# A change to a kernel

A Trainium2 kernel in Tile. Each change is traced through the code before it is run; then its result is given, and at the end why.

## The inputs

From the reference program:

~~~python
D_MODEL = 1024
BATCH = 1
SEQ = 1024
DEPTH = 1
CTX_LEN = 256
GRID_W = 64
D_MIX = D_MODEL
D_ATTN = D_MIX // 2
D_CONV = D_MIX - D_ATTN
HEAD_DIM = 64
N_Q_HEADS = D_ATTN // HEAD_DIM
N_KV_HEADS = 2
GROUP = N_Q_HEADS // N_KV_HEADS
ROPE_AXIS_DIM = HEAD_DIM // 2
ROPE_THETA = 10000.0
Q_BLOCK = 128
CONV_WIDTH = 31
CONV_PAD = (CONV_WIDTH - 1) // 2
EPS = 1e-6
Q_LO, Q_HI = 0, D_ATTN
K_LO, K_HI = Q_HI, Q_HI + N_KV_HEADS * HEAD_DIM
V_LO, V_HI = K_HI, K_HI + N_KV_HEADS * HEAD_DIM
ZA_LO, ZA_HI = V_HI, V_HI + D_ATTN
GLU_LO, GLU_HI = ZA_HI, ZA_HI + 2 * D_CONV
ZC_LO, ZC_HI = GLU_HI, GLU_HI + D_CONV
D_IN = ZC_HI
kernel_name = "hybrid_gqa_conformer_prefix_dit_layer"
_drawn_inputs = setup_inputs
def setup_inputs(seed: int = 0) -> dict:
    key = jax.random.key(seed)
    ks = jax.random.split(key, 20)
    nrm = jax.random.normal
    f32 = jnp.float32
    return {
        "x": nrm(ks[0], (BATCH, SEQ, D_MODEL), f32),
        "c": nrm(ks[1], (BATCH, D_MODEL), f32),
        "ctx": nrm(ks[2], (BATCH, CTX_LEN, D_MODEL), f32),
        "c_ctx": nrm(ks[3], (D_MODEL,), f32),
        "w_mod": nrm(ks[4], (DEPTH, D_MODEL, 3 * D_MODEL), f32) * D_MODEL ** -0.5,
        "b_mod": nrm(ks[5], (DEPTH, 3 * D_MODEL), f32) * 0.02,
        "norm_w": 1.0 + 0.05 * nrm(ks[6], (DEPTH, D_MODEL), f32),
        "w_in": nrm(ks[7], (DEPTH, D_MODEL, D_IN), f32) * D_MODEL ** -0.5,
        "q_norm_w": 1.0 + 0.05 * nrm(ks[8], (DEPTH, HEAD_DIM), f32),
        "k_norm_w": 1.0 + 0.05 * nrm(ks[9], (DEPTH, HEAD_DIM), f32),
        "conv_w": nrm(ks[10], (DEPTH, CONV_WIDTH, D_CONV), f32) * CONV_WIDTH ** -0.5,
        "conv_b": nrm(ks[11], (DEPTH, D_CONV), f32) * 0.02,
        "conv_ln_w": 1.0 + 0.05 * nrm(ks[12], (DEPTH, D_CONV), f32),
        "conv_ln_b": nrm(ks[13], (DEPTH, D_CONV), f32) * 0.02,
        "w_pw": nrm(ks[14], (DEPTH, D_CONV, D_CONV), f32) * D_CONV ** -0.5,
        "b_pw": nrm(ks[15], (DEPTH, D_CONV), f32) * 0.02,
        "w_out": nrm(ks[16], (DEPTH, D_MIX, D_MODEL), f32) * D_MIX ** -0.5,
    }
def setup_inputs(seed=0):
    import zlib
    import numpy as np
    out = dict(_drawn_inputs(seed))
    spreads = {}
    factors = {'ctx': 6.54,
     'b_mod': 3.93,
     'norm_w': 3.327,
     'q_norm_w': 8.0,
     'k_norm_w': 8.0,
     'conv_b': 8.0,
     'conv_ln_w': 4.802,
     'conv_ln_b': 8.0,
     'b_pw': 8.0}
    for name, (base, spread) in spreads.items():
        noise = np.random.default_rng([zlib.crc32(name.encode()), seed]).standard_normal(out[name].shape)
        drawn = base * np.exp(spread * noise) if base else spread * noise
        out[name] = __import__('jax').numpy.asarray(drawn.astype(out[name].dtype))
    for name, factor in factors.items():
        out[name] = (out[name] * factor).astype(out[name].dtype)
    return out
~~~

## The kernel

This version passes the check below. Parts that the changes do not touch are left out, as marked.

~~~python
from contextlib import ExitStack
import numpy as np
import concourse.bass as bass
import concourse.tile as tile
from concourse import mybir
from concourse.masks import make_identity
F32 = mybir.dt.float32
F32R = mybir.dt.float32r
BF16 = mybir.dt.bfloat16
AF = mybir.ActivationFunctionType
ALU = mybir.AluOpType
AX = mybir.AxisListType
PSUM = bass.MemoryType.PSUM
DRAM = bass.MemoryType.DRAM
P = 128
D = 1024
S = 1024
CTX = 256
NK = 8
DH = 64
KEYS = S + CTX
NKT = KEYS // P
CW = 31
PAD = (CW - 1) // 2
EPS = 1e-6
Q0, K0, ZA0, A0, G0, ZC0 = 0, 512, 768, 1280, 1792, 2304
ORDER = {
    "qa00": 0.0, "qb00": 1.04, "ma00": 2.04, "mb00": 2.2, "ex00": 3.76, "qa01": 3.85, "qb01": 4.53,
    "ma01": 4.67, "qa10": 4.92, "mb01": 5.68, "ex01": 6.68, "ma10": 7.84, "qb10": 7.85, "tr00": 9.04,
    "hi00": 9.12, "mb10": 9.25, "qa11": 10.61, "tr01": 10.82, "lo00": 11.28, "ex10": 11.29,
    "ra01": 11.91, "ma11": 11.95, "qb11": 12.11, "mb11": 12.21, "tr02": 12.52, "ra02": 12.61, "tr03": 12.72,
    "ex11": 13.94, "tr04": 14.13, "hi01": 14.29, "ra03": 15.32, "hi02": 15.33, "rz0": 15.73,
    "lo01": 16.12, "hi04": 16.52, "tr10": 16.57, "lo04": 16.94, "hi10": 17.07, "lo10": 17.18, "tr11": 17.88,
    "tr12": 18.15, "lo02": 18.2, "ra11": 18.85, "ra12": 19.38, "hi11": 19.67, "tr13": 19.76, "pv00": 19.87,
    "hi12": 19.92, "pv01": 19.97, "gs0": 19.98, "tr14": 20.25, "hi03": 20.45, "ra13": 20.56, "lo03": 21.12,
    "hi14": 22.35, "lo14": 23.44, "pv02": 23.58, "pv03": 24.18, "lo11": 25.13, "pv04": 25.21, "ol0": 25.34,
    "lo12": 25.5, "ad0": 26.34, "hi13": 26.94, "pv10": 27.39, "pv11": 27.57, "lo13": 28.72, "rz1": 29.84,
    "pv12": 30.43, "pv13": 30.65, "gs1": 30.74, "pv14": 31.13, "ol1": 32.16, "gt": 32.99, "ad1": 33.15, "mu": 33.33,
    "mh": 35.48, "ml": 36.74,
}
PERIOD = 13.4
ORDER0 = "qa00"
QTAG = {1: "acc", 2: "t", 3: "acc"}
QP = (-2.0, -1.99), (3.9, 3.91), (7.09, 7.19)
QN = 1.32, 7.57, 8.5
QS = 6.0, 11.0, 13.45
QT = 4.0
TAP, AHEAD = 1.33, 3.0
NPT = 0, 0, 5, 5
MODE = "DRRRD"
TAIL = 15 * PERIOD
CLOSE = 14
LN = 21.19, 23.45, 23.51, 27.61, 30.37, 30.38
SILU = 24.23
FIN = [], [(0, 0)], [(0, 1)], [(0, 2), (0, 3), (0, 4)]
OA = 23.31, 25.5, 31.35
WP = 8
WPS = 7.0
MODF = 3
TLO = ['dp', 'pp', 'pp', 'dd', 'dd', 'dd', 'pd', 'dd']
START = (
    "L0 X0 L1 Q0 C0 W0 X1 Q1 L2 Y D0 Q2 R2 R0 L3 L4 Q3 R3 S0 | R1 C1 P00 P10 U00 W1 Q5 D1 M00 Q6 Q7 Q4 U10 R5 R4 R6 "
    "P20 R7 C2 M10 T3 P01 P11 V D2 U01 M01 P21 U11 C3 L5 M11 T4 D3 U20 C4 T5 U21 M21 M20 D4 L6 P30 U30 M30 C5 S1 "
    "P31 D5 T6 U31 L7 M31 P40 P50 U40 P41 M40 U41 C6 T7 D6 U50 M41 C7 P60 P51 D7 U51 U60 M50 P61 U61 M60 M51 P70 "
    "U70 P71 M61 U71 M70 M71"
)
class Layer:
    def __init__(self, ctx, tc, a):
        self.tc, self.nc, self.a = tc, tc.nc, a
        pool = lambda name, **kw: ctx.enter_context(tc.tile_pool(name=name, **kw))
        self.cst = pool("cst", bufs=1)
        self.big = pool("big", bufs=34)
        self.e5 = pool("e5", bufs=4)
        self.wk = pool("wk", bufs=8)
        self.sm = pool("sm", bufs=6)
        self.dram = pool("dram", bufs=1, space=DRAM)
        self.conv_queue, self.tap_queue = [], []
        self.t_pe = self.t_dve = 0.0
    def b4(self, shape, name, dt=F32):
        return self.big.tile(shape, dt, tag="b", name=name)
    def w2(self, shape, name, dt=F32):
        return self.wk.tile(shape, dt, tag="w", name=name)
    def small(self, shape, name, tag, bufs=4):
        return self.sm.tile(shape, F32, tag=tag, name=name, bufs=bufs)
    def bank(self, tag, name, dt=F32):
        raise NotImplementedError
    def split(self, hi, lo, src, hi_on="act", lo_on="dve"):
        nc = self.nc
        if hi_on == "act":
            nc.scalar.activation(hi, src, AF.Copy)
        else:
            (nc.gpsimd if hi_on == "pool" else nc.vector).tensor_copy(out=hi, in_=src)
        eng = nc.gpsimd if lo_on[0] == "p" else nc.vector
        eng.tensor_sub(out=lo, in0=src, in1=hi.bitcast(F32))
    def rstd(self, out, ss, scale):
        nc = self.nc
        n = out.shape[1]
        nc.vector.tensor_scalar(out=out, in0=ss, scalar1=scale, scalar2=EPS, op0=ALU.mult, op1=ALU.add)
        nc.gpsimd.tensor_tensor(out=out, in0=out, in1=self.mhalf[:, 0:n], op=ALU.pow)
    def pace(self, pe, dve):
        self.t_pe += pe
        for _ in range(round(pe / 5)):
            if self.tap_queue:
                self.tap_queue.pop(0)[1]()
        while self.conv_queue and self.t_dve + TAP <= self.t_pe + AHEAD:
            self.conv_queue.pop(0)()
            self.t_dve += TAP
        self.t_dve = max(self.t_dve, self.t_pe) + dve
    def setup(self):
        nc, a, cst = self.nc, self.a, self.cst
        row = lambda ap, n: ap.rearrange("o (r f) -> (o r) f", f=P)[0:n]
        crow = self.w2([16, P], "crow")
        brow = self.w2([40, P], "brow")
        nc.sync.dma_start(out=crow[0:8], in_=row(a["c"], 8))
        nc.scalar.dma_start(out=crow[8:16], in_=a["c_ctx"].rearrange("(r f) -> r f", f=P))
        nc.scalar.dma_start(out=brow[0:16], in_=row(a["b_mod"], 16))
        nc.scalar.dma_start(out=brow[16:24], in_=row(a["norm_w"], 8))
        for i, n in enumerate(("conv_b", "conv_ln_w", "conv_ln_b", "b_pw")):
            nc.scalar.dma_start(out=brow[24 + 4 * i:28 + 4 * i], in_=row(a[n], 4))
        self.ident = ident = cst.tile([P, P], F32, name="ident")
        make_identity(nc, ident)
        self.identr = cst.tile([P, P], F32R, name="identr")
        nc.vector.tensor_copy(out=self.identr, in_=ident)
        self.mhalf = cst.tile([P, 16], F32, name="mhalf")
        nc.gpsimd.memset(self.mhalf, -0.5)
        self.ones = cst.tile([P, P], F32, name="ones")
        nc.gpsimd.memset(self.ones, 1.0)
        pc = self.bank("t", "pc")
        nc.tensor.transpose(out=pc[:, 0:16], in_=crow, identity=ident[0:16, 0:16])
        self.sc = sc = cst.tile([P, 16], F32, name="sc")
        nc.scalar.activation(sc, pc[:, 0:16], AF.Silu)
        self.chl = chl = cst.tile([P, NK, 4], F32R, name="chl")
        cv = chl.rearrange("p k (s w) -> p w s k", w=2)
        scv = sc.rearrange("p (s k) -> p s k", s=2)
        nc.vector.tensor_copy(out=cv[:, 0], in_=scv)
        nc.vector.tensor_sub(out=cv[:, 1], in0=scv, in1=cv[:, 0].bitcast(F32))
        pb = self.bank("t", "pb")
        nc.tensor.transpose(out=pb[:, 0:40], in_=brow, identity=ident[0:40, 0:40])
        self.bcol = bcol = cst.tile([P, 24], F32, name="bcol")
        nc.vector.tensor_copy(out=bcol[:, 0:8], in_=pb[:, 0:8])
        nc.vector.tensor_scalar(out=bcol[:, 8:16], in0=pb[:, 8:16], scalar1=1.0, scalar2=None, op0=ALU.add)
        nc.vector.tensor_copy(out=bcol[:, 16:24], in_=pb[:, 16:24])
        self.vcol = cst.tile([P, 16], F32, name="vcol")
        nc.vector.tensor_copy(out=self.vcol, in_=pb[:, 24:40])
        self.modc = cst.tile([P, NK, 4], F32, name="modc")
    def tap_rows(self):
        self.cwrow = self.w2([CW, 512], "cwrow")
        self.nc.sync.dma_start(out=self.cwrow, in_=self.a["conv_w"].rearrange("o w c -> (o w) c"))
    def taps(self):
        nc = self.nc
        pw = self.bank("t", "pcw")
        for b in range(4):
            nc.tensor.transpose(out=pw[:, b * 32:b * 32 + CW], in_=self.cwrow[:, b * P:(b + 1) * P],
                                identity=self.ident[0:CW, 0:CW])
        self.cw = self.cst.tile([P, 4, 32], F32, name="cw")
        nc.vector.tensor_copy(out=self.cw[:, :, 0:CW],
                              in_=pw[:, 0:128].rearrange("p (b w) -> p b w", w=32)[:, :, 0:CW])
    def tables(self):
        nc, a, cst = self.nc, self.a, self.cst
        wq = cst.tile([P, DH], F32, name="wq")
        self.wkn = wk = cst.tile([P, DH], F32, name="wkn")
        nc.sync.dma_start(out=wq, in_=a["q_norm_w"].partition_broadcast(P))
        nc.sync.dma_start(out=wk, in_=a["k_norm_w"].partition_broadcast(P))
        cs = self.b4([P, 2, 8, DH], "cs")
        nc.sync.dma_start(out=cs, in_=a["rope"].rearrange("s (t p) d -> p s t d", p=P))
        nc.vector.tensor_scalar(out=wq, in0=wq, scalar1=1.0 / 8.0, scalar2=None, op0=ALU.mult)
        self.tq = self.b4([P, 2, 8, DH], "tq")
        self.tk = self.b4([P, 2, 8, DH], "tk")
        for t, w in ((self.tk, wk), (self.tq, wq)):
            nc.gpsimd.tensor_mul(out=t.rearrange("p s t d -> p (s t) d"), in0=cs.rearrange("p s t d -> p (s t) d"),
                                 in1=w.unsqueeze(1).broadcast_to([P, 16, DH]))
    def w_stage(self, src, cols, name, h):
        st = self.b4([P, 4, 256], f"{name}s{h}")
        o = 0
        for c0, w in cols:
            self.nc.sync.dma_start(out=st[:, :, o:o + w],
                                   in_=src[h * 512:(h + 1) * 512, c0:c0 + w].rearrange("(k p) n -> p k n", p=P))
            o += w
        return st
    def w_split(self, st, name, shape=(P, 4, 256), **on):
        hi = self.b4(list(shape), f"{name}h", F32R)
        lo = self.b4(list(shape), f"{name}l", F32R)
        self.split(hi, lo, st, **on)
        return hi, lo
    def load_w(self, src, cols, name, **on):
        hl = []
        for h in range(2):
            st = self.w_stage(src, cols, name, h)
            hl.append(self.w_split(st, f"{name}{h}", **on))
        return [x[0] for x in hl], [x[1] for x in hl]
    def mod_load(self, j):
        nc = self.nc
        wm = self.a["w_mod"][0]
        cols = [(j * P, P), (D + j * P, P)]
        if j >= MODF:
            self.wms[j] = [self.w_stage(wm, cols, f"wm{j}", h) for h in range(2)]
            return
        self.wms[j] = []
        for h in range(2):
            st = self.e5.tile([P, 4, 256], F32, tag="e", name=f"wm{j}{h}")
            for i, (c0, w) in enumerate(cols):
                nc.sync.dma_start(out=st[:, :, i * P:(i + 1) * P],
                                  in_=wm[h * 512:(h + 1) * 512, c0:c0 + w].rearrange("(k p) n -> p k n", p=P))
            self.wms[j].append(st)
    def mod_split(self, j):
        hl = [self.w_split(st, f"wm{j}{h}", lo_on=TLO[j][h]) for h, st in enumerate(self.wms[j])]
        self.wms[j] = [x[0] for x in hl], [x[1] for x in hl]
    def mod_mm(self, j):
        nc = self.nc
        parts = j >= MODF
        n = 4 if parts else 2
        self.rows = rows = self.bank("m", f"mrow{j}")
        ws = self.wms.pop(j)
        scv = self.sc.rearrange("p (s k) -> p s k", s=2)
        for k in range(NK):
            for i, w in enumerate(ws if parts else (ws,)):
                nc.tensor.matmul(rows[0:n, 0:256], lhsT=self.chl[:, k, :] if parts else scv[:, :, k],
                                 rhs=w[k // 4][:, k % 4, :], start=k == 0 and i == 0,
                                 stop=k == NK - 1 and (i == 1 or not parts))
    def mod_cols(self, j):
        nc = self.nc
        parts = j >= MODF
        n = 4 if parts else 2
        rs = self.w2([4, 256], f"mrs{j}")
        nc.vector.tensor_copy(out=rs[0:n], in_=self.rows[0:n, 0:256])
        mc = self.bank("m", f"mcol{j}")
        for i in range(2):
            nc.tensor.transpose(out=mc[:, n * i:n * i + n], in_=rs[0:n, i * P:(i + 1) * P],
                                identity=self.ident[0:n, 0:n])
        if parts:
            mt = self.small([P, 4], f"mt{j}", "mt", 2)
            nc.vector.tensor_reduce(out=mt, in_=mc[:, 0:8].rearrange("p (a w) -> p a w", w=2), axis=AX.X, op=ALU.add)
        else:
            mt = mc
        c = self.bcol
# ... lines 236 to 239 left out
    def gate(self):
        nc, a = self.nc, self.a
        acc = self.b4([P, D], "gacc")
        ws = []
        def load(k):
            ws.append(self.b4([P, D], f"wg{k}"))
            nc.sync.dma_start(out=ws[k], in_=a["w_mod"][0, k * P:(k + 1) * P, 2 * D:3 * D])
        def add(k):
            if k == 0:
                nc.vector.tensor_scalar(out=acc, in0=ws[k], scalar1=self.sc[:, 0:1], scalar2=None, op0=ALU.mult)
            else:
                nc.vector.scalar_tensor_tensor(out=acc, in0=ws[k], scalar=self.sc[:, k:k + 1], in1=acc, op0=ALU.mult,
                                               op1=ALU.add)
        def total():
            self.gb = self.b4([P, D], "gb")
            nc.sync.dma_start(out=self.gb, in_=a["b_mod"][:, 2 * D:3 * D].partition_broadcast(P))
            for h in range(2):
                ps = self.bank("t", f"gps{h}")
                sl = slice(h * 512, (h + 1) * 512)
                nc.tensor.matmul(ps, lhsT=self.ones, rhs=acc[:, sl], start=True, stop=True)
                nc.vector.tensor_add(out=self.gb[:, sl], in0=ps, in1=self.gb[:, sl])
        return [lambda k=k: (load(k), add(k)) for k in range(NK)] + [total]
    def load_tokens(self, src, n, name):
        xs = []
        for t in range(n):
            x = self.b4([P, D], f"{name}{t}")
            self.nc.sync.dma_start(out=x, in_=src[t * P:(t + 1) * P, :])
            xs.append(x)
        return xs
    def norm_stats(self, x):
        junk = self.wk.tile([P, D], BF16, tag="w", name="junk")
        ss = self.small([P, 1], "ss", "ss")
        self.nc.scalar.activation(junk, x, AF.Square, accum_out=ss)
        r = self.small([P, 1], "rs", "rs")
        self.rstd(r, ss, 1.0 / D)
        return r
    def norm_tokens(self, xs):
        for x in xs:
            r = self.norm_stats(x)
            self.nc.vector.tensor_scalar(out=x, in0=x, scalar1=r, scalar2=None, op0=ALU.mult)
        return xs
    def turn_x(self, j, h):
        self.tp[j, h] = tp = self.bank("t", f"xt{j}{h}")
        for i in range(4):
            self.nc.tensor.transpose(out=tp[:, i * P:(i + 1) * P], in_=self.xs[h * 4 + i][:, j * P:(j + 1) * P],
                                     identity=self.ident)
    def make_u(self, j, h):
        if h == 0:
            self.uh.append(self.b4([P, S], f"uh{j}", F32R))
            self.ul.append(self.b4([P, S], f"ul{j}", F32R))
        u = self.w2([P, 512], f"u{j}{h}")
        self.nc.scalar.activation(u, self.tp[j, h], AF.Identity, bias=self.modc[:, j, 0:1], scale=self.modc[:, j, 2:3])
        sl = slice(h * 512, (h + 1) * 512)
        self.split(self.uh[j][:, sl], self.ul[j][:, sl], u, hi_on="dve", lo_on=("dve", "pool")[h])
    def make_uctx(self):
        nc = self.nc
        xs = self.norm_tokens(self.load_tokens(self.a["ctx"][0], 2, "cx"))
        self.ch, self.cl = [], []
        for h in range(2):
            hi = self.b4([P, 4, CTX], f"uch{h}", F32R)
            lo = self.b4([P, 4, CTX], f"ucl{h}", F32R)
            for jj in range(2):
                tp = self.bank("t", f"ct{h}{jj}")
                u = self.w2([P, 2, CTX], f"uc{h}{jj}")
                for i in range(2):
                    j = h * 4 + jj * 2 + i
                    for t in range(2):
                        nc.tensor.transpose(out=tp[:, i * CTX + t * P:i * CTX + (t + 1) * P],
                                            in_=xs[t][:, j * P:(j + 1) * P], identity=self.ident)
                    nc.scalar.activation(u[:, i], tp[:, i * CTX:(i + 1) * CTX], AF.Identity,
                                         bias=self.modc[:, j, 1:2], scale=self.modc[:, j, 3:4])
                sl = slice(jj * 2, jj * 2 + 2)
                self.split(hi[:, sl], lo[:, sl], u, hi_on="dve")
            self.ch.append(hi)
            self.cl.append(lo)
    def mm_T(self, acc, w, c, k, first, last, halves=(0, 1)):
        nc = self.nc
        hs, ls = w
        wh, wl = hs[k // 4][:, k % 4, c:c + P], ls[k // 4][:, k % 4, c:c + P]
        steps = [(wh, self.uh), (wh, self.ul), (wl, self.uh)]
        for i, (ww, uu) in enumerate(steps):
            for h in halves:
                nc.tensor.matmul(acc[h], lhsT=ww, rhs=uu[k][:, h * 512:(h + 1) * 512],
                                 start=first and i == 0, stop=last and i == 2)
    def proj_T(self, w, c, name):
        acc = [self.bank("acc", f"{name}{h}") for h in range(2)]
        for k in range(NK):
            self.mm_T(acc, w, c, k, k == 0, k == NK - 1)
        return acc
    def proj_tok(self, w, g, name, ctx=False, tag="acc"):
        acc = self.bank(tag, name)
        for t in range(2):
            self.mm_tok(acc, w, g, t, ctx)
        return acc.rearrange("p (t n) -> p t n", t=2)
    def mm_tok(self, acc, w, g, t, ctx=False):
        hs, ls = w
        for k in range(NK):
            if ctx:
                uh, ul = (u[k // 4][:, k % 4, t * P:(t + 1) * P] for u in (self.ch, self.cl))
            else:
                sl = slice((2 * g + t) * P, (2 * g + t + 1) * P)
                uh, ul = self.uh[k][:, sl], self.ul[k][:, sl]
            wh, wl = hs[k // 4][:, k % 4, :], ls[k // 4][:, k % 4, :]
            for i, (x, y) in enumerate(((uh, wh), (uh, wl), (ul, wh))):
                self.nc.tensor.matmul(acc[:, t * 256:(t + 1) * 256], lhsT=x, rhs=y, start=k == 0 and i == 0,
                                      stop=k == NK - 1 and i == 2)
    def glu(self, b, pa, pg):
        nc = self.nc
        up = self.e5.tile([P, S + 2 * PAD], F32, tag="e", name=f"up{b}")
        nc.gpsimd.memset(up[:, 0:PAD], 0.0)
        nc.gpsimd.memset(up[:, S + PAD:S + 2 * PAD], 0.0)
        for h in range(2):
            sg = self.w2([P, 512], f"sg{b}{h}")
            nc.scalar.activation(sg, pg[h], AF.Sigmoid)
            nc.vector.tensor_mul(out=up[:, PAD + h * 512:PAD + (h + 1) * 512], in0=pa[h], in1=sg)
        st = {}
        npt = NPT[b]
        cw, bias = self.cw[:, b], self.vcol[:, b:1 + b]
        def tap2(w):
            if w == CW - npt:
                st["y2"] = self.b4([P, S], f"yz{b}")
            for o in (0, 512):
                y2 = st["y2"][:, o:o + 512]
                if w == CW - npt:
                    nc.scalar.activation(y2, up[:, w + o:w + o + 512], AF.Identity, scale=cw[:, w:w + 1], bias=bias)
                else:
                    t = self.w2([P, 512], f"ct{b}{w}{o}")
                    nc.scalar.activation(t, up[:, w + o:w + o + 512], AF.Copy, scale=cw[:, w:w + 1])
                    nc.gpsimd.tensor_add(out=y2, in0=y2, in1=t)
        def tap(w):
            if w == 0:
                while self.tap_queue and self.tap_queue[0][0] == b:
                    self.tap_queue.pop(0)[1]()
                st["y"] = self.py.tile([P, S], F32, tag="y", name=f"yp{b}") if b < 3 else self.b4([P, S], f"y{b}")
            y = out = st["y"]
            last = w == CW - npt - 1
            if last and b < 3:
                out = self.b4([P, S], f"y{b}")
            if w == 0 and npt == 0:
                nc.vector.tensor_scalar(out=y, in0=up[:, 0:S], scalar1=cw[:, 0:1], scalar2=bias, op0=ALU.mult,
                                        op1=ALU.add)
            else:
                nc.vector.scalar_tensor_tensor(out=out, in0=up[:, w:w + S], scalar=cw[:, w:w + 1],
                                               in1=y if w else st["y2"], op0=ALU.mult, op1=ALU.add)
            if last:
                self.y.append(out)
        for w in range(CW - npt, CW):
            self.tap_queue.append((b, lambda w=w: tap2(w)))
        for w in range(CW - npt):
            self.conv_queue.append(lambda w=w: tap(w))
    def silu_zc(self, b, acc):
        nc = self.nc
        z = self.b4([P, S], f"zc{b}")
        for h in range(2):
            nc.scalar.activation(z[:, h * 512:(h + 1) * 512], acc[h], AF.Silu)
        nc.sync.dma_start(out=self.zc_d[:, b, :], in_=z)
    def ln_stats(self, g, t):
        nc = self.nc
        if t == 0:
            self.ns[g] = self.e5.tile([P, 2, 512], F32, tag="e", name=f"n{g}")
        tp = self.bank("t", f"yt{g}{t}")
        for b in range(4):
            nc.tensor.transpose(out=tp[:, b * P:(b + 1) * P],
                                in_=self.y[b][:, (2 * g + t) * P:(2 * g + t + 1) * P], identity=self.ident)
        n = self.ns[g][:, t]
        nc.scalar.activation(n, tp, AF.Copy)
        st = self.small([P, 6], "bst", "bst")
# ... lines 407 to 410 left out
    def ln_norm(self, g):
        for t in range(2):
            n, mv = self.ns[g][:, t], self.mv[g, t]
            self.nc.vector.tensor_scalar(out=n, in0=n, scalar1=mv[:, 0:1], scalar2=mv[:, 2:3], op0=ALU.subtract,
                                         op1=ALU.mult)
    def ln_swish(self, g):
        nc = self.nc
        self.zcr[g] = self.b4([P, 4, 256], f"zcr{g}")
        nc.sync.dma_start(out=self.zcr[g], in_=self.zc_d[:, :, g * 256:(g + 1) * 256])
        sh = self.b4([P, 4, 256], f"sh{g}", F32R)
        sl = self.b4([P, 4, 256], f"sl{g}", F32R)
        for bb in range(2):
            tp = self.bank("t", f"nt{g}{bb}")
            s = self.w2([P, 2, 256], f"s{g}{bb}")
            for i in range(2):
# ... lines 426 to 433 left out
    def pointwise(self, g, wp):
        nc = self.nc
        sh, sl = self.s[g]
        hi = self.b4([P, 4, 256], f"mch{g}", F32R)
        lo = self.b4([P, 4, 256], f"mcl{g}", F32R)
        for ob in range(2):
# ... lines 440 to 442 left out
            for i in range(2):
                o = acc[:, i * 256:(i + 1) * 256]
                for kb in range(4):
                    wh, wl = hi_w[:, kb, i * P:(i + 1) * P], lo_w[:, kb, i * P:(i + 1) * P]
                    for q, (x, y) in enumerate(((wh, sh), (wh, sl), (wl, sh))):
                        nc.tensor.matmul(o, lhsT=x, rhs=y[:, kb, :], start=kb == 0 and q == 0,
                                         stop=kb == 3 and q == 2)
                b = 2 * ob + i
                nc.vector.scalar_tensor_tensor(out=m[:, i], in0=o, scalar=self.vcol[:, 12 + b:13 + b],
# ... lines 452 to 454 left out
    def norm_rope(self, ps, nh, g, table, name):
# ... lines 456 to 466 left out
        if table is None:
            for t in range(2):
                nc.vector.tensor_mul(out=out[:, t * nh:(t + 1) * nh], in0=pv[:, t],
                                     in1=self.wkn.unsqueeze(1).broadcast_to([P, nh, DH]))
        else:
            t1 = self.w2([P, 2, nh, DH], f"{name}t1")
            t2 = self.w2([P, 2, nh, DH], f"{name}t2")
            for i, t in enumerate((t1, t2)):
                nc.vector.tensor_mul(out=t, in0=pv, in1=table[:, i, 2 * g:2 * g + 2, :].unsqueeze(2)
                                     .broadcast_to([P, 2, nh, DH]))
# ... lines 477 to 481 left out
        nc.gpsimd.tensor_mul(out=out, in0=out, in1=r.unsqueeze(2).broadcast_to([P, n, DH]))
        return out
    def kv(self, g, ps, ctx=False):
        nc = self.nc
        kt0 = 2 * g
# ... lines 487 to 489 left out
        nc.vector.tensor_sub(out=vd[:, :, :, 1, :], in0=vs, in1=vd[:, :, :, 0, :].bitcast(F32))
        k = self.norm_rope(ps[:, :, 0:128], 2, g, None if ctx else self.tk, f"k{g}")
        kd = self.b4([P, 4, 2, 2, DH], f"kd{g}", F32R)
        kb = k.unsqueeze(2).broadcast_to([P, 4, 2, DH])
        nc.scalar.activation(kd[:, :, 0], kb, AF.Copy)
        nc.vector.tensor_sub(out=kd[:, :, 1], in0=kb, in1=kd[:, :, 0].bitcast(F32))
        for kvh in range(2):
            tp = self.bank("t", f"kt{g}{kvh}", F32R)
            for w in range(2):
                for t in range(2):
                    nc.tensor.transpose(out=tp[:, w * 256 + t * P:w * 256 + (t + 1) * P],
                                        in_=kd[:, 2 * t + kvh, w].rearrange("p s d -> p (s d)"),
                                        identity=self.identr)
            nc.scalar.activation(self.kT[kvh][:, :, kt0 * P:(kt0 + 2) * P],
                                 tp.bitcast(F32).rearrange("p (w n) -> p w n", w=2), AF.Copy)
    def q(self, c, g, ps):
        return self.norm_rope(ps, 4, g, self.tq, f"q{c}{g}")
    def q_split(self, c, g, x):
        hl = self.b4([P, 8, 2, DH], f"hl{c}{g}", F32R)
        self.split(hl[:, :, 0], hl[:, :, 1], x)
        return hl
    def q_turn(self, c, g, hl, hp):
        nc = self.nc
        if hp == 0:
            self.qT[c].append(self.b4([P, 4, 256], f"qT{c}{g}", F32R))
        tp = self.bank("t", f"qt{c}{g}{hp}", F32R)
        for i in range(2):
            for t in range(2):
                nc.tensor.transpose(out=tp[:, i * 256 + t * P:i * 256 + (t + 1) * P],
                                    in_=hl[:, 4 * t + 2 * hp + i].rearrange("p s d -> p (s d)"),
                                    identity=self.identr)
        nc.scalar.activation(self.qT[c][g][:, 2 * hp:2 * hp + 2], tp.bitcast(F32).rearrange("p (w n) -> p w n", w=2),
                             AF.Copy)
    def silu_za(self, c, gp, accs):
        nc = self.nc
        z = self.b4([P, 4, 256], f"za{c}{gp}")
        for i, acc in enumerate(accs):
            nc.scalar.activation(z[:, 2 * i:2 * i + 2], acc, AF.Silu)
        nc.sync.dma_start(out=self.za_d[:, 4 * gp:4 * gp + 4, c * 256:(c + 1) * 256], in_=z)
    def op_q(self, u, t, part):
        nc, st = self.nc, self.st[u]
        g, h = u
        qt, kT = self.qT[h // 4][g], self.kT[h // 4]
        s0 = t * KEYS
        own = ((0, 512), (512, 512)) if t == 0 else ((256, 512), (768, 512))
        shared = ((1024, 256),) if t == 0 else ((0, 256),)
        before = [self.s_use[t], self.s_use[1 - t]] if part else [self.s_use[t]]
        for k0, n in shared if part else own:
            for w in range(2):
                mm = nc.tensor.matmul(self.s5[:, s0 + k0:s0 + k0 + n], lhsT=qt[:, h % 4, t * P:(t + 1) * P],
                                      rhs=kT[:, w, k0:k0 + n], start=w == 0, stop=w == 1)
                self.s_deps("PE", mm, [x for x in before if x])
        st["q", t, part] = mm.ins
    def s_deps(self, eng, ins, needs):
        tc = self.tc
        for x in needs:
            tc.add_manual_dep(ins.ins, x.name, self.sync_dep, reason="banks of s5")
        for e in ("PE", "DVE", "ACT"):
            if e != eng:
                tc.declare_no_dep(ins.ins, group="s5" + e, keep=needs, reason="other banks of s5")
        tc.add_to_no_dep_group("s5" + eng, ins.ins)
    def op_ma(self, u, t):
        st = self.st[u]
        st["nm", t] = nm = self.small([P, 2], "nm", "nm")
        r = self.nc.vector.reduce_max(out=nm[:, 0:1], in_=self.s5[:, 1536 * t:1536 * t + 1024], axis=AX.X, negate=True)
        self.s_deps("DVE", r, [st["q", t, 0]])
    def op_mb(self, u, t):
        st = self.st[u]
        nm = st["nm", t]
        junk = self.sm.tile([P, 256], BF16, tag="mj", name="mj", bufs=2)
        r = self.nc.vector.tensor_scalar(out=junk, in0=self.s5[:, 1024 + 256 * t:1280 + 256 * t], scalar1=-1.0,
                                         scalar2=nm[:, 0:1], op0=ALU.mult, op1=ALU.min, accum_out=nm[:, 1:2])
        self.s_deps("DVE", r, [st["q", t, 1]])
        st["mb", t] = r.ins
    def op_ex(self, u, t):
        nc, st = self.nc, self.st[u]
        if "z" not in st:
            st["z"] = self.small([P, 2], "z", "z")
        st["e", t] = e = self.e5.tile([P, KEYS], F32, tag="e", name=f"e{u[0]}{u[1]}{t}")
        ex = nc.scalar.activation(e, self.s5[:, t * KEYS:(t + 1) * KEYS], AF.Exp, bias=st["nm", t][:, 1:2],
                                  accum_out=st["z"][:, t:t + 1])
        self.s_deps("ACT", ex, [st["q", t, 0], st["q", t, 1], st["mb", t]])
        self.s_use[t] = ex.ins
    def op_tr(self, u, k):
        nc, st = self.nc, self.st[u]
        st["T", k] = tp = self.bank("t", f"pt{u[0]}{u[1]}{k}")
        for i in range(2):
            for t in range(2):
                nc.tensor.transpose(out=tp[:, i * 256 + t * P:i * 256 + (t + 1) * P],
                                    in_=st["e", t][:, (2 * k + i) * P:(2 * k + i + 1) * P], identity=self.ident)
    def op_ra(self, u, k):
        if MODE[k] == "D":
            return
        st = self.st[u]
        st["p", k] = self.b4([P, 2, 512], f"p{u[0]}{u[1]}{k}", F32R)
        st["raw", k] = raw = self.w2([P, 512], f"raw{u[0]}{u[1]}{k}")
        self.nc.scalar.activation(raw, st["T", k], AF.Copy)
        st["T", k] = raw
    def op_hi(self, u, k):
        nc, st = self.nc, self.st[u]
        if MODE[k] == "D":
            st["p", k] = p = self.b4([P, 2, 512], f"p{u[0]}{u[1]}{k}", F32R)
            nc.scalar.activation(p[:, 0], st["T", k], AF.Copy)
        else:
            nc.vector.tensor_copy(out=st["p", k][:, 0], in_=st["T", k])
    def op_lo(self, u, k):
        nc, st = self.nc, self.st[u]
        eng = nc.vector if MODE[k] == "D" else nc.gpsimd
        p = st["p", k]
        eng.tensor_sub(out=p[:, 1], in0=st["T", k], in1=p[:, 0].bitcast(F32))
    def op_pv(self, u, k):
        nc, st = self.nc, self.st[u]
        if k == 0:
            st["pv"] = self.pv_bank(u)
        for i in range(2):
            kt = 2 * k + i
            for j in range(2):
                nc.tensor.matmul(st["pv"][:, 0:256], lhsT=self.v[:, kt, u[1] // 4].rearrange("p w d -> p (w d)"),
                                 rhs=st["p", k][:, j, i * 256:(i + 1) * 256], start=kt == 0 and j == 0,
                                 stop=kt == 9 and j == 1)
    def op_rz(self, u):
        st = self.st[u]
        st["rz"] = self.small([P, 2], "rz", "rz")
        self.nc.vector.reciprocal(out=st["rz"], in_=st["z"])
    def op_gs(self, u):
        nc, st = self.nc, self.st[u]
        g, h = u
        if h % 2 == 0:
            self.gs = self.w2([P, 2, P], f"gs{g}{h}")
        st["gs"] = self.gs
        c = (h % 2) * DH
        nc.gpsimd.tensor_mul(out=self.gs[:, :, c:c + DH], in0=self.zas[g][:, :, h * DH:(h + 1) * DH],
                             in1=st["rz"].unsqueeze(2).broadcast_to([P, 2, DH]))
    def op_ol(self, u):
        nc, st = self.nc, self.st[u]
        rows = slice((u[1] % 2) * DH, (u[1] % 2 + 1) * DH)
        st["ol"] = self.w2([P, 256], f"ol{u[0]}{u[1]}")
        nc.scalar.activation(st["ol"][rows], st["pv"][DH:P, 0:256], AF.Copy)
    def op_ad(self, u):
        nc, st = self.nc, self.st[u]
        rows = slice((u[1] % 2) * DH, (u[1] % 2 + 1) * DH)
        if u[1] % 2 == 0:
            self.mm = self.w2([P, 256], f"mm{u[0]}{u[1]}")
        st["mm"] = self.mm
        nc.vector.tensor_add(out=self.mm[rows], in0=st["pv"][0:DH, 0:256], in1=st["ol"][rows])
    def op_gt(self, u):
        nc, st = self.nc, self.st[u]
        st["gt"] = tp = self.bank("t", f"gt{u[0]}{u[1]}")
        for t in range(2):
            nc.tensor.transpose(out=tp[:, t * P:(t + 1) * P], in_=st["gs"][:, t], identity=self.ident)
    def op_mu(self, u):
        st = self.st[u]
        st["m"] = self.w2([P, 256], f"ma{u[0]}{u[1]}")
        self.nc.vector.tensor_mul(out=st["m"], in0=st["gt"][:, 0:256], in1=st["mm"])
    def op_mh(self, u):
        g, h = u
        if h == 1:
            self.ma.append((self.b4([P, 4, 256], f"mah{g}", F32R), self.b4([P, 4, 256], f"mal{g}", F32R)))
        self.nc.scalar.activation(self.ma[g][0][:, h // 2], self.st[u]["m"], AF.Copy)
    def op_ml(self, u):
        g, h = u
        self.nc.gpsimd.tensor_sub(out=self.ma[g][1][:, h // 2], in0=self.st[u]["m"],
                                  in1=self.ma[g][0][:, h // 2].bitcast(F32))
# ... lines 653 to 655 left out
        self.st = {u: {} for u in units}
# ... lines 657 to 677 left out
        self.st = {}
    def out_w(self, n, i, **on):
        return self.w_split(self.out_stage(n, i), f"wo{n}{i}", [P, 2, 512], **on)
    def out_stage(self, n, i):
        st = self.b4([P, 2, 512], f"wo{n}{i}s")
        self.nc.sync.dma_start(out=st, in_=self.a["w_out"][0, i * 256:(i + 1) * 256, n * 512:(n + 1) * 512]
                               .rearrange("(k p) n -> p k n", p=P))
        return st
    def out_mm(self, n, t, w, half):
        if half == 0:
            self.oacc[n, t] = self.bank("acc", f"o{n}{t}")
        mh, ml = (self.mc if half else self.ma)[t // 2]
        o = self.oacc[n, t]
        sl = slice(t % 2 * P, (t % 2 + 1) * P)
        for k in range(4):
            h, l = mh[:, k, sl], ml[:, k, sl]
            wh, wl = (x[:, k % 2, :] for x in w[2 * half + k // 2])
            for i, (p, q) in enumerate(((h, wh), (h, wl), (l, wh))):
                self.nc.tensor.matmul(o, lhsT=p, rhs=q, start=half == k == i == 0,
                                      stop=half == 1 and k == 3 and i == 2)
    def out_store(self, n, t):
        nc, a = self.nc, self.a
        c0 = n * 512
        if t % 2 == 0:
            self.xr[n] = self.b4([P, 2, 512], f"xr{n}{t}")
            nc.sync.dma_start(out=self.xr[n], in_=a["x"][0, t * P:(t + 2) * P, c0:c0 + 512].rearrange(
                "(t p) n -> p t n", p=P))
        r = self.w2([P, 512], f"r{n}{t}")
        for o0, o1 in [(0, 256), (256, 512)] if (n, t) == (1, 7) else [(0, 512)]:
            nc.vector.tensor_mul(out=r[:, o0:o1], in0=self.oacc[n, t][:, o0:o1], in1=self.gb[:, c0 + o0:c0 + o1])
            nc.vector.tensor_add(out=r[:, o0:o1], in0=r[:, o0:o1], in1=self.xr[n][:, t % 2, o0:o1])
            nc.sync.dma_start(out=a["out"][0, t * P:(t + 1) * P, c0 + o0:c0 + o1], in_=r[:, o0:o1])
    def run(self):
        tc, a = self.tc, self.a
        w_in, w_out, w_pw = a["w_in"][0], a["w_out"][0], a["w_pw"][0]
        self.uh, self.ul, self.y, self.ma, self.mc = [], [], [], [], {}
        self.qT = [[], []]
        self.zcr, self.ns, self.mv, self.s, self.oacc, self.xr = {}, {}, {}, {}, {}, {}
        self.zc_d = self.dram.tile([P, 4, S], F32, name="zc_d")
        self.za_d = self.dram.tile([P, 8, 512], F32, name="za_d")
        self.kT = [self.cst.tile([P, 2, KEYS], F32R, name=f"kT{i}") for i in range(2)]
        self.v = self.cst.tile([P, NKT, 2, 2, DH], F32R, name="v")
        psum = lambda name, bufs: tc.tile_pool(name=name, bufs=bufs, space=PSUM)
        with ExitStack() as ctx:
            pt = ctx.enter_context(psum("pt", 2))
            pools = {"t": pt}
            self.bank = lambda tag, name, dt=F32: pools[tag].tile([P, 512], dt, tag=tag, name=name)
# ... lines 725 to 730 left out
            with ExitStack() as att:
                ps = att.enter_context(psum("ps", 1))
                self.s5 = ps.tile([P, 2 * KEYS], F32, tag="s5", name="s5")
                self.pv_bank = lambda u: pv.tile([P, 512], F32, tag="acc", name=f"pv{u[0]}{u[1]}")
# ... lines 735 to 739 left out
                def proj(g, t):
                    if t == 0:
                        acc[g] = self.bank(QTAG[g], f"q1{g}")
                    self.mm_tok(acc[g], wq, g, t)
# ... lines 744 to 753 left out
                def stage(n):
                    if n[1] == "o":
                        st[n] = self.out_stage(0, src[n])
                    else:
                        st[n] = self.w_stage(w_pw, [(src[n], 256)], n, 0)
                    wt[n] = [self.b4(list(st[n].shape), f"{n}{x}", F32R) for x in "hl"]
                def split(n, h):
                    hi, lo, x = (x.rearrange("p a b -> p (a b)")[:, 512 * h:512 * h + 512] for x in (*wt[n], st[n]))
                    self.split(hi, lo, x, hi_on="pool", lo_on="pool")
                for i, n in enumerate(src):
                    add((WP + 2 * i - 1) * PERIOD, lambda n=n: stage(n))
                    for h in range(2):
                        add((WP + 2 * i + h) * PERIOD + WPS, lambda n=n, h=h: split(n, h))
                nw = []
                def tail_pools():
                    att.close()
                    pools["acc"] = ctx.enter_context(psum("po", 4))
                    pw = ctx.enter_context(psum("pw", 1))
                    self.pw_bank = lambda g, ob: (pw, pv)[ob].tile([P, 512], F32, tag="acc", name=f"pw{g}{ob}")
                    nw.extend([wt["wo0"], wt["wo1"]])
                add(TAIL + CLOSE, tail_pools)
                steps = []
                for g in range(4):
                    steps += [lambda g=g: self.ln_stats(g, 0), lambda g=g: self.ln_stats(g, 1),
                              lambda g=g: self.ln_norm(g), lambda g=g: self.ln_swish(g)]
                for f, t in zip(steps, LN):
                    add(TAIL + t, f)
                add(TAIL + SILU, lambda: self.nc.scalar.activation(self.small([P, 1], "sj", "sj"), self.ones[:, 0:1],
                                                                   AF.Silu))
                for g, t in enumerate(OA):
                    add(TAIL + t, lambda g=g: self.out_mm(0, g, nw, 0))
                self.attention(hooks)
            ws, done = {0: nw, 1: []}, []
            def finish(n, t):
                done.append((n, t))
                if n or t >= len(OA):
                    self.out_mm(n, t, ws[n], 0)
                self.out_mm(n, t, ws[n], 1)
                self.out_store(n, t)
            nw.extend(self.out_w(0, i, lo_on="pool") for i in (2, 3))
            for g in range(4):
                for i in range(4 * g, 4 * g + 4):
# ... lines 796 to 800 left out
                if g:
                    ws[1].append(self.out_w(1, g - 1, lo_on="pool"))
            for n in range(2):
                for t in range(8):
                    if (n, t) not in done:
                        finish(n, t)
                        if len(ws[1]) < 4:
                            ws[1].append(self.out_w(1, 3, lo_on="pool"))
    GLU = staticmethod(lambda b: [(A0 + b * P, P), (G0 + b * P, P)])
    def start(self, w_in):
        self.setup()
        x, wcol = self.a["x"][0], self.GLU(0)
        self.wms, self.xs, self.tp, st, w, r = {}, [None] * 8, {}, {}, ([], []), {}
        pa = [self.bank("acc", f"a0{h}") for h in range(2)]
        pg = [self.bank("acc", f"g0{h}") for h in range(2)]
        def tokens(h):
            self.xs[4 * h:4 * h + 4] = self.load_tokens(x[h * 512:(h + 1) * 512], 4, f"x{h}")
        def split(h):
            for part, t in zip(w, self.w_split(st[h], f"wglu0{h}")):
                part.append(t)
        def mm(j, h):
            self.mm_T(pg, w, P, j, j == 0, j == NK - 1, (h,))
            self.mm_T(pa, w, 0, j, j == 0, j == NK - 1, (h,))
        def scale(i):
            self.nc.vector.tensor_scalar(out=self.xs[i], in0=self.xs[i], scalar1=r.pop(i), scalar2=None, op0=ALU.mult)
        steps = {"L": self.mod_load, "X": tokens, "W": lambda h: st.update({h: self.w_stage(w_in, wcol, "wglu0", h)}),
                 "S": split, "T": self.mod_split, "C": self.mod_mm, "D": self.mod_cols,
                 "Q": lambda i: r.update({i: self.norm_stats(self.xs[i])}), "R": scale,
                 "P": self.turn_x, "Y": self.tap_rows, "V": self.taps, "U": self.make_u, "M": mm}
        first, rest = START.split("|")
        with self.tc.manual_schedule():
            for step in first.split():
                steps[step[0]](*(int(i) for i in step[1:]))
        for step in rest.split():
            steps[step[0]](*(int(i) for i in step[1:]))
        return pa, pg
    def project(self, acc0, w_in):
        self.glu(0, *acc0)
        seq = [("glu", 1), ("kv", 0), ("glu", 2), ("zc", 0), ("glu", 3), ("zc", 1), ("za", 0), ("za", 1), ("q", 0),
               ("q", 1)]
        colsof = {"glu": self.GLU, "kv": lambda i: [(K0, 256)], "zc": lambda i: [(ZC0 + 256 * i, 256)],
                  "za": lambda i: [(ZA0 + 256 * i, 256)], "q": lambda i: [(Q0 + 256 * i, 256)]}
        load = lambda s: self.load_w(w_in, colsof[s[0]](s[1]), f"w{s[0]}{s[1]}", lo_on="pool")
        nw = load(seq[0])
        self.tables()
        hl = {}
        for i, (kind, b) in enumerate(seq):
            w, nw = nw, load(seq[i + 1]) if i + 1 < len(seq) else None
            if kind == "glu":
                pg = self.proj_T(w, P, f"g{b}")
                self.pace(10.3, 0)
                pa = self.proj_T(w, 0, f"a{b}")
                self.pace(10.3, 1.3)
                self.glu(b, pa, pg)
                if b == 1:
                    self.conv_queue += self.gate()
                    self.make_uctx()
                    self.pace(2.5, 5)
            elif kind == "kv":
                for g in range(5):
                    acc = self.proj_tok(w, g, f"kv{g}", ctx=g == 4)
                    self.pace(5.2, 2.3)
                    self.kv(g, acc, ctx=g == 4)
            elif kind == "zc":
                for j in range(2):
                    acc = self.proj_T(w, j * P, f"zc{b}{j}")
                    self.pace(10.3, 0)
                    self.silu_zc(2 * b + j, acc)
            elif kind == "za":
                for gp in range(2):
                    accs = []
                    for i2 in range(2):
                        accs.append(self.proj_tok(w, 2 * gp + i2, f"za{b}{gp}{i2}"))
                        self.pace(5.2, 0)
                    self.silu_za(b, gp, accs)
            elif kind == "q":
                for g in range(4 if b == 0 else 1):
                    acc = self.proj_tok(w, g, f"q{b}{g}", tag="t" if b else "acc")
                    self.pace(5.2, 2.5)
                    x = self.q(b, g, acc)
                    if b == g == 0:
                        x = self.q_split(0, 0, x)
                        for hp in range(2):
                            self.q_turn(0, 0, x, hp)
                    else:
                        hl[b, g] = self.q_split(b, g, x)
        for fn in self.conv_queue:
            fn()
        return w, hl
def rope_const():
    t = np.arange(S)
    freqs = (np.float32(10000.0) ** (-np.arange(0, 32, 2, dtype=np.float32) / np.float32(32))).astype(np.float32)
    ar = (t // 64).astype(np.float32)[:, None] * freqs[None, :]
    ac = (t % 64).astype(np.float32)[:, None] * freqs[None, :]
    cos = np.concatenate([np.cos(ar), np.cos(ar), np.cos(ac), np.cos(ac)], axis=1)
    sin = np.concatenate([np.sin(ar), -np.sin(ar), np.sin(ac), -np.sin(ac)], axis=1)
    return np.ascontiguousarray(np.stack([cos, sin]).astype(np.float32))
_INS = ["x", "c", "ctx", "c_ctx", "w_mod", "b_mod", "norm_w", "w_in", "q_norm_w", "k_norm_w", "conv_w", "conv_b",
        "conv_ln_w", "conv_ln_b", "w_pw", "b_pw", "w_out"]
def build(tc, aps):
    with ExitStack() as ctx:
        Layer(ctx, tc, aps).run()
def kernel(**inputs):
# ... lines 904 to 909 left out
    for n, v in host.items():
        arrays[f"in_{n}"] = v
        aps[n] = nc.dram_tensor(f"in_{n}", v.shape, mybir.dt.from_np(v.dtype), kind="ExternalInput").ap()
    aps["out"] = nc.dram_tensor("out_0", (1, S, D), F32, kind="ExternalOutput").ap()
# ... lines 914 to 916 left out
    res = run_bass_kernel_spmd(nc, [arrays], [0])
    return res.results[0]["out_0"]
~~~

## The check

Each version is built for the chip and then run in the instruction-level simulator with its race detector on. The run must end, and the outputs must be finite and agree with the reference within bounds. A version can fail by a data race, a semaphore race, a deadlock, NaN or inf, wrong values, a read of memory that it has not written, or a refusal by the build. The simulator fills memory that was never written with NaN and refuses most reads of bytes that still belong to an earlier tile. Tile gives a tile its slot at its first write; tiles of one tag take their slots in the order in which the code first writes them, while other ready work may be reordered; a deadlock over slots is found when the kernel is built.

## Change 1, to the kernel above

~~~diff
--- before.py
+++ after.py
@@ -188,6 +188,14 @@
             st = self.w_stage(src, cols, name, h)
             hl.append(self.w_split(st, f"{name}{h}", **on))
         return [x[0] for x in hl], [x[1] for x in hl]
+    def load_za(self, w_in):
+        hl = []
+        for i in range(4):
+            st = self.b4([P, 2, 512], f"wza{i}s")
+            self.nc.sync.dma_start(out=st, in_=w_in[i * 256:(i + 1) * 256, ZA0:ZA0 + 512].rearrange(
+                "(k p) n -> p k n", p=P))
+            hl.append(self.w_split(st, f"wza{i}", (P, 2, 512), lo_on="pool"))
+        return [x[0] for x in hl], [x[1] for x in hl]
     def mod_load(self, j):
         nc = self.nc
         wm = self.a["w_mod"][0]
@@ -343,6 +351,16 @@
             for i, (x, y) in enumerate(((uh, wh), (uh, wl), (ul, wh))):
                 self.nc.tensor.matmul(acc[:, t * 256:(t + 1) * 256], lhsT=x, rhs=y, start=k == 0 and i == 0,
                                       stop=k == NK - 1 and i == 2)
+    def proj_za(self, w, i):
+        hs, ls = w
+        acc = self.bank("acc", f"za{i}")
+        sl = slice(i * P, (i + 1) * P)
+        for k in range(NK):
+            uh, ul = self.uh[k][:, sl], self.ul[k][:, sl]
+            wh, wl = hs[k // 2][:, k % 2, :], ls[k // 2][:, k % 2, :]
+            for j, (x, y) in enumerate(((uh, wh), (uh, wl), (ul, wh))):
+                self.nc.tensor.matmul(acc, lhsT=x, rhs=y, start=k == 0 and j == 0, stop=k == NK - 1 and j == 2)
+        return acc
     def glu(self, b, pa, pg):
         nc = self.nc
         up = self.e5.tile([P, S + 2 * PAD], F32, tag="e", name=f"up{b}")
@@ -520,12 +538,12 @@
                                     identity=self.identr)
         nc.scalar.activation(self.qT[c][g][:, 2 * hp:2 * hp + 2], tp.bitcast(F32).rearrange("p (w n) -> p w n", w=2),
                              AF.Copy)
-    def silu_za(self, c, gp, accs):
-        nc = self.nc
-        z = self.b4([P, 4, 256], f"za{c}{gp}")
-        for i, acc in enumerate(accs):
-            nc.scalar.activation(z[:, 2 * i:2 * i + 2], acc, AF.Silu)
-        nc.sync.dma_start(out=self.za_d[:, 4 * gp:4 * gp + 4, c * 256:(c + 1) * 256], in_=z)
+    def silu_za(self, i, accs):
+        nc = self.nc
+        z = self.b4([P, 2, 512], f"za{i}")
+        for t, acc in enumerate(accs):
+            nc.scalar.activation(z[:, t], acc, AF.Silu)
+        nc.sync.dma_start(out=self.za_d[:, 2 * i:2 * i + 2, :], in_=z)
     def op_q(self, u, t, part):
         nc, st = self.nc, self.st[u]
         g, h = u
@@ -836,11 +854,12 @@
         return pa, pg
     def project(self, acc0, w_in):
         self.glu(0, *acc0)
-        seq = [("glu", 1), ("kv", 0), ("glu", 2), ("zc", 0), ("glu", 3), ("zc", 1), ("za", 0), ("za", 1), ("q", 0),
+        seq = [("glu", 1), ("kv", 0), ("glu", 2), ("zc", 0), ("glu", 3), ("zc", 1), ("za", 0), ("q", 0),
                ("q", 1)]
         colsof = {"glu": self.GLU, "kv": lambda i: [(K0, 256)], "zc": lambda i: [(ZC0 + 256 * i, 256)],
-                  "za": lambda i: [(ZA0 + 256 * i, 256)], "q": lambda i: [(Q0 + 256 * i, 256)]}
-        load = lambda s: self.load_w(w_in, colsof[s[0]](s[1]), f"w{s[0]}{s[1]}", lo_on="pool")
+                  "q": lambda i: [(Q0 + 256 * i, 256)]}
+        load = lambda s: self.load_za(w_in) if s[0] == "za" else self.load_w(
+            w_in, colsof[s[0]](s[1]), f"w{s[0]}{s[1]}", lo_on="pool")
         nw = load(seq[0])
         self.tables()
         hl = {}
@@ -867,12 +886,12 @@
                     self.pace(10.3, 0)
                     self.silu_zc(2 * b + j, acc)
             elif kind == "za":
-                for gp in range(2):
+                for i in range(4):
                     accs = []
-                    for i2 in range(2):
-                        accs.append(self.proj_tok(w, 2 * gp + i2, f"za{b}{gp}{i2}"))
-                        self.pace(5.2, 0)
-                    self.silu_za(b, gp, accs)
+                    for t in range(2):
+                        accs.append(self.proj_za(w, 2 * i + t))
+                        self.pace(5.0, 0)
+                    self.silu_za(i, accs)
             elif kind == "q":
                 for g in range(4 if b == 0 else 1):
                     acc = self.proj_tok(w, g, f"q{b}{g}", tag="t" if b else "acc")
~~~

### Trace

1. The hunks, in order:
 - `load_za` is new. Four times it takes a stage, a hi and a lo tile `[P, 2, 512]` (4 KiB) from tag `b`, which has `bufs=34`. The rows are `i*256:(i+1)*256`, the columns `ZA0:ZA0 + 512`.
 - `proj_za` is new. It takes one `acc` bank per 128 tokens and runs 24 matmuls of 512 columns.
 - `silu_za` now writes a `[P, 2, 512]` `b` tile and stores it to `za_d[:, 2i:2i+2, :]`.
 - `seq` loses `("za", 1)`, and `load` branches to `load_za`.
 - The loop makes four trips of two projections, with `pace(5.0, 0)` after each.

2. Indices and values. The K index of row `i*256 + kk*128 + p` is block `2i + kk`, and `hs[k // 2][:, k % 2, :]` reads k=0 from tile 0 slot 0, k=3 from tile 1 slot 1 and k=7 from tile 3 slot 1. The columns run 768 to 1280, which is the old za0 and za1 together. The products are hi·hi, hi·lo and lo·hi as before. `start` is true only at k=0, j=0, and `stop` only at k=7, j=2. Values agree.

3. Legality. The output is 512 fp32 per partition, one 2 KiB bank, which the Trainium skill (PSUM) gives as the limit for one matmul. The whole bank is one accumulation group, so no second `first_mm` falls in it. The lo subtraction on gpsimd reads `src` and `hi`, both SBUF. `nc.scalar.activation(z[:, t], acc, AF.Silu)` reads PSUM on ScalarE, which is allowed. Closed.

4. DRAM layout. `za_d` is `[P, 8, 512]`. Trip i=0 stores tokens 0 and 1, i=3 stores 6 and 7; together they cover all 8 blocks and all 512 channels, each once. The old stores filled the same positions. Closed by `self.za_d[:, 2 * i:2 * i + 2, :]`.

5. Slots of tag `b`. Weights held through za rise from 4 tiles to 8, while the next weights are loaded before za is computed: `w, nw = nw, load(seq[i + 1])`. Does 34 hold? This needs the position of the conv queue, which allocates `y` tiles. Its order is: taps of glu0, items 1 to 31; glu1, 32 to 62; `gate`, 63 to 71; glu2 (26 taps), 72 to 97; glu3, 98 to 123.

6. `pace` by hand (items emitted so far, `t_dve`):
 - glu1: 17, 23.91; after `make_uctx`: 18, 30.24.
 - The five kv paces: 18, 20, 23, 25, 27; `t_dve` 53.71, `t_pe` 49.1.
 - glu2: 33, then 41, 73.63. zc0: 48, then 55, 92.25.
 - glu3: 63, then 71, 114.83, `t_pe` 110.9.
 So when `load_za` is reached, y0, y1 and `gb` exist. `yz2` exists too, taken by the `tap_queue` pops in zc0.

7. Live `b` tiles at `load_za`: uh and ul 16, zc1 weights 4, y0, y1, gb 3, yz2 1, `tq` 1 (needed by q). That is 25. The load peaks with three finished pairs plus stage, hi and lo: 25 + 6 + 3 = 34. It fits with nothing spare.

8. zc1. The first pace pops two `tap2` of b=3, so `yz3` is taken while `yz2` is still unread: 16 + 4 + 8 + 3 + 1 + 1 + 1 = 34. Fits. Then items 72 to 78 go out, and item 72 is the last reader of yz2. The `zc` tile then makes 34 again. The second pace reaches 85, `t_dve` 133.45, `t_pe` 131.5.

9. za begins with `load` of q0. Live: 16 + 8 za + 3 + yz3 + tq = 29. The load peaks at 29 + 2 + 3 = 34, then settles at 33 with four q0 weight tiles.

10. za trips, with `pace(5.0, 0)`:
 - After `proj_za(0)`: `t_pe` 136.5, items to 89, 138.77.
 - After `proj_za(1)`: items to 93, 144.09. `silu_za(0)` takes z0: 34, and z0 goes after its DMA.
 - After `proj_za(2)`: limit 149.5, items to 97, 149.41. Item 97 is glu2's last tap, so `out = self.b4([P, S], f"y{b}")` takes y2. Live: 34.
 - After `proj_za(3)`: limit 154.5, items to 100. Item 98 is glu3's tap 0, where `self.b4([P, S], f"y{b}")` takes y3.

11. Live at item 98, before y3: uh and ul 16, za weights 8, q0 weights 4, gb, y0, y1, y2 4, yz3 1, tq 1: 34. The first write of y3 is the `scalar_tensor_tensor` with `in1=y if w else st["y2"]`, so it reads yz3 while writing y3. Tile 35 is needed. A rounding shift of one item in step 10 only moves y2 into the same fourth pace; the sum stays.

12. Can a slot come free without y3?
 - yz3: its last reader is the write of y3 itself.
 - uh, ul, tq, q0 weights: readers are in q, whose `hl` and `qT` tiles of tag `b` come later in code.
 - y0, y1, y2, gb: readers lie in the tail.
 - za weights: every `proj_za` through number 7 reads all eight.
 So only the completion of `proj_za(7)` would help.

13. Can PE finish `proj_za(7)` first? z1 is first written in `silu_za(1)`, after y3 in code, so under the tag's order it waits for y3. Until z1 and the following z tiles are written, banks 2 and 3 are not read, nor 4 to 7. That asks for six `acc` banks at once. The pool lines in `run` are left out, so the size of `acc` is not printed. PSUM has 8 banks, `pt` holds 2, and `start` runs tag `m` beside `acc`, with `pa` and `pg` crossing into `project`. With one `m` bank at least, that `acc` pool can have five banks at most. Then `proj_za(7)` cannot get a bank, and the wait closes: y3 on za weights, za weights on `proj_za(7)`, that on z1, z1 on y3.

14. Is the count itself plausible against the passing code? There, za0 and za1 hold four tiles each in turn, so the same moment needs 30 plus y3, 31. Later, at q0 with g=2, it is 16 + 8 + 5 + tq + qT + two hl = 33. Both fit in 34, which agrees with the constant. `norm_rope` and other left-out parts could only add tiles.

15. Weighing. Values, layout and operand rules hold, and no new unordered access was found. The fault met first is slot exhaustion of tag `b` at y3 during za, on any schedule that keeps the tag's order. The forecast is a deadlock found at build. The remaining doubt is the unseen `acc` pool size.

Verdict before the run: it deadlocks (chance of passing: 8 in 100).

### Result

The version deadlocked.

~~~text
DeadlockException: Deadlock detected!
Tile y3_2176 (needed by I-2177, InstTensorScalarPtr from kernel.py::400) is waiting for a slot of tag 'b' of pool 'big' (bufs=34); all of that tag's slots are held by gb_1856, tq_781, uh0_248, uh1_294, uh2_421, uh3_488, uh4_569, uh5_624, uh6_676, uh7_714, ul0_249, ul1_295, ul2_422, ul3_489, ul4_570, ul5_625, ul6_677, ul7_715, wq00h_2043, wq00l_2044, wq01h_2049, wq01l_2050, wza0h_1875, wza0l_1876, wza1h_1881, wza1l_1882, wza2h_1887, wza2l_1888, wza3h_1893, wza3l_1894, y0_1477, y1_1780, y2_2149, yz3_1947.
Tile za6_2246 (needed by I-2247, InstMatmult from kernel.py::362) is waiting for a slot of tag 'acc' of pool 'pa' (bufs=4); all of that tag's slots are held by za2_2121, za3_2151, za4_2184, za5_2213.
If the tiles on a line above must be live at the same time, raise bufs= for their tag or give some of them another tag.
  line 933, in kernel: with tile.TileContext(nc, schedule_with_timeline_sim=True) as tc:
~~~

## Trying a fix

Step 11 found this: the message's 34 holders match its list, wq00h to wq01l included, and y3_2176 is tile 35. Za6_2246's wait on four `acc` banks is step 13's. Deferring q0's load frees four slots; the widened projection stays.

~~~diff
--- before.py
+++ after.py
@@ -865,5 +865,5 @@
         hl = {}
         for i, (kind, b) in enumerate(seq):
-            w, nw = nw, load(seq[i + 1]) if i + 1 < len(seq) else None
+            w, nw = nw, load(seq[i + 1]) if i + 1 < len(seq) and kind != "za" else None
             if kind == "glu":
                 pg = self.proj_T(w, P, f"g{b}")
@@ -893,4 +893,5 @@
                         self.pace(5.0, 0)
                     self.silu_za(i, accs)
+                nw = load(("q", 0))
             elif kind == "q":
                 for g in range(4 if b == 0 else 1):
~~~

At y3 the count becomes 16 + 8 + 4 + yz3 + tq + y3 = 31, and one z tile makes 32. The q0 load then follows every za projection in code, so the eight za weights can drain without it. From q0 on, the tiles are those of the passing version. The zc1 peak of 34 is unchanged and was already passed. Left-out tiles remain the main risk. Chance of passing: 90 in 100.

The patched version passed the check.

The run confirms that loading q0's weights after the za trips cures the shortage; the patched version was not run on a chip. `load_za`, `proj_za` and the wider stores stay. Given up is the overlap of that load with all but the last za projection: its first tile now comes after the last z tile in tag order, and the first write of that z tile reads the bank of `proj_za(6)`. By the trace's count, zc1 still peaks at 34 of 34, so nothing is spare there.

## Why change 1 failed

The rule is the check's stated slot behaviour: tiles of one tag are first written in code order, so a tile that finds no slot also holds back every later tile of its tag. Here the only slots that could come free depend on such a later tile. Before the change, y3 came in za0's pass, with za0's four weight tiles and the next four, za1's, both held: 30 slots, 31 with y3.

On a chip. The build stops while the instructions are being ordered, so no program exists and nothing reaches a chip.

The trace in hindsight. Steps 11 to 13 decided it and hold. The item counts of steps 6 and 10 recount to the same figures: 71 before `load_za`, then 97 and 100 in the third and fourth za paces.

Step 13 rested on a left-out pool line and could only bound `acc` at five banks. The message prints `bufs=4`, so the projection that stalls is already za6, and the open doubt of step 15 is settled. Step 14's remark that left-out parts could add tiles is settled by the message for the moment of y3: no tile of theirs is among the holders. The patched version's pass shows that the slots suffice in q0 as well, but it does not prove the count of 33 there.

To carry over. When a change keeps more tiles of a shared tag alive, recount that tag at every tile first written while they live, including those a paced queue emits there. Where no slot is left, ask whether every slot that could come free waits, directly or through a bank of another pool, on that tile or on a later tile of the same tag.
